# A change to a kernel

A Trainium2 kernel in Tile. Each change is traced through the code before it is run; then its result is given, and at the end why.

## The inputs

From the reference program:

~~~python
D_MODEL = 1024
BATCH = 1
SEQ = 256
DEPTH = 2
DEC_BATCH = 8
DEC_SEQ = 4
PAST_LEN = 2048
PAGE_SIZE = 128
EPS = 1e-6
N_MEM = 256
D_FF = 2816
DN_HEADS = 4
DN_DK = 128
DN_DV = 128
DN_CONV = 4
DN_CHUNK = 64
DN_QK_W = DN_HEADS * DN_DK
DN_V_W = DN_HEADS * DN_DV
DN_CONV_W = 2 * DN_QK_W + DN_V_W
SC_WIDTH = 512
SC_CONV = 3
MLA_HEADS = 8
MLA_Q_RANK = 256
MLA_KV_RANK = 256
MLA_NOPE = 64
MLA_ROPE = 32
MLA_V = 64
MLA_QK_HD = MLA_NOPE + MLA_ROPE
ROPE_THETA = 10000.0
Q_BLOCK = 128
MEM_HEADS = 4
MEM_HD = 128
MEM_W = MEM_HEADS * MEM_HD
N_BRANCH = 4
IN_SIZES = (DN_CONV_W, DN_V_W, DN_HEADS, DN_HEADS, SC_WIDTH, SC_WIDTH, SC_WIDTH,
            MLA_Q_RANK, MLA_KV_RANK, MLA_ROPE, MEM_W, N_BRANCH * D_MODEL)
N_IN = (DN_CONV_W + DN_V_W + 2 * DN_HEADS + 3 * SC_WIDTH + MLA_Q_RANK + MLA_KV_RANK
        + MLA_ROPE + MEM_W + N_BRANCH * D_MODEL)
kernel_name = 'hybrid_deltanet_conv_mla_memory_macaron_step'
F32 = jnp.float32
~~~

The reference program's inputs, by name, type and shape:

~~~text
x_prompt: float32 [1, 256, 1024]
x_sample: float32 [8, 4, 1024]
state_dn_S: float32 [2, 8, 4, 128, 128]
state_dn_conv: float32 [2, 8, 3, 1536]
state_sc_conv: float32 [2, 8, 2, 512]
cache_mla_ckv: float32 [2, 160, 128, 256]
cache_mla_krope: float32 [2, 160, 128, 32]
cache_mem_k: float32 [2, 8, 256, 4, 128]
cache_mem_v: float32 [2, 8, 256, 4, 128]
page_table: int32 [8, 16]
mem_prompt: float32 [1, 256, 1024]
ffn1_norm: float32 [2, 1024]
ffn1_w_gu: float32 [2, 1024, 5632]
ffn1_w_down: float32 [2, 2816, 1024]
mix_norm: float32 [2, 1024]
w_in: float32 [2, 1024, 8744]
dn_conv_w: float32 [2, 4, 1536]
dn_A_log: float32 [2, 4]
dn_dt_bias: float32 [2, 4]
dn_norm: float32 [2, 128]
dn_w_out: float32 [2, 512, 1024]
sc_conv_w: float32 [2, 3, 512]
sc_w_out: float32 [2, 512, 1024]
mla_q_norm_a: float32 [2, 256]
mla_w_q_b: float32 [2, 256, 768]
mla_kv_norm_a: float32 [2, 256]
mla_w_kv_b: float32 [2, 256, 1024]
mla_q_norm: float32 [2, 96]
mla_k_norm: float32 [2, 96]
mla_w_out: float32 [2, 512, 1024]
mem_norm: float32 [2, 1024]
mem_w_kv: float32 [2, 1024, 1024]
mem_q_norm: float32 [2, 128]
mem_k_norm: float32 [2, 128]
mem_w_out: float32 [2, 512, 1024]
w_o: float32 [2, 1024, 1024]
ffn2_norm: float32 [2, 1024]
ffn2_w_gu: float32 [2, 1024, 5632]
ffn2_w_down: float32 [2, 2816, 1024]
~~~

## The kernel

This version passes the check below. Parts that the changes do not touch are left out, as marked.

~~~python
import numpy as np
import concourse.bass as bass
import concourse.tile as tile
from concourse import mybir
F32 = mybir.dt.float32
F32R = mybir.dt.float32r
BF16 = mybir.dt.bfloat16
I32 = mybir.dt.int32
AF = mybir.ActivationFunctionType
ALU = mybir.AluOpType
AX = mybir.AxisListType
PSUM = bass.MemoryType.PSUM
D, KD = 1024, 8
NFF = 22
TP, NB, TS = 256, 8, 4
NS = NB * TS
T = TP + NS
NH = 4
MH = 8
NPG = 16
EPS = 1e-6
BIG = 1.0e30
NCONV = 3 + TP + NB * 7
NSC = 2 + TP + NB * 6
RAW, SUB = 1024, 512
CONST_PARTS = [
    ("ident", 128), ("ones96", 128), ("ut64", 128), ("bo64", 128), ("ut4", 128), ("bo4", 128),
    ("newm", 32), ("repk", 128), ("repq", 128),
    ("blk4", 4), ("i32s", 32), ("bmp", 8), ("hm", 4), ("sel", 2), ("cs", T), ("kt", T), ("iota", 1), ("iota32", 1),
]
PAR_PARTS = [
    ("g_f1", 8), ("g_mix", 8), ("g_f2", 8), ("g_mem", 8), ("cw", 48), ("scw", 12), ("dng", 1), ("alog", 10),
    ("dtb", 10), ("qna", 2), ("kvna", 2), ("gq", 1), ("gk", 1), ("mqn", 1), ("mkn", 1),
]
def offsets(parts):
    out, n = {}, 0
    for name, w in parts:
        out[name] = (n, w)
        n += w
    return out, n
MASK_PARTS = [("lv", 768), ("bm", 256), ("mg64", 128), ("mg4", 128), ("causal", 256)]
CO, NCST = offsets(CONST_PARTS)
MO, NMSK = offsets(MASK_PARTS)
PO, NPAR = offsets(PAR_PARTS)
STEP_KEYS = {"mk": "memk", "di": "dnp", "mq": "mqp", "ml": "mlp"}
OUT_KEYS = {0: "dnout", 1: "scout", 2: "mlaout", 3: "memout"}
def weave(a, b, every=1):
    b = list(b)
    out = []
    for i, t in enumerate(a):
        out += t
        if i % every == every - 1 and b:
            out += b.pop(0)
    return out + [t for u in b for t in u]
def branch(br):
    u = [[("g", br, 0)]] + [[("g", br, m), ("y", br, m - 1)] for m in range(1, KD)]
    u[-1].append(("y", br, KD - 1))
    return u
def stage_ab():
    side = [[("mk", m)] for m in range(4)] + [[("mv",)]]
    side += [[("si", m, 0), ("si", m, 1)] if j == 0 else [("si", m, 2), ("sc", m)] for m in range(4) for j in range(2)]
    side += [[("kr",)], [("z", 0)], [("z", 1)]]
    mem = {1 + b: [("ms", b)] for b in range(NB)}
# ... lines 64 to 67 left out
    for t in range(14):
        a += [("di", t)] if t < 12 else []
        a += side.pop(0) if side and t else []
        a += [("dq", t - 3)] if 3 <= t < 11 else []
        a += [("dc", t - 2)] if t > 1 else []
        a += mem.get(t, [])
    tail = [[("mo", 2), ("mo", 3)], [("mh", 2)], [("mo", 4), ("mo", 5)], [("mh", 3)], [("mo", 6), ("mo", 7)]]
    return a + weave(side, tail)
def stage_c():
    a = [("ml", 0), ("ml", 1), ("qn",), ("ml", 2), ("ml", 3), ("kn",), ("z", 2), ("z", 3), ("g", 3, 0), ("dg",)]
    chain = [[("q", h), ("q", h + 1)] + [("qh", h - 2), ("qh", h - 1)] * (h > 0) for h in range(0, MH, 2)]
    chain += [[("kw",), ("qh", 6), ("qh", 7)], [("k", 0), ("k", 1), ("kh", 0), ("kh", 1)]]
    chain += [[("kh", 2), ("kh", 3), ("k", 2), ("k", 3)], [("kh", h) for h in range(4, MH)] + [("sp",)]]
    for h0 in (0, 4):
        chain += [[("a", h0)], [("b", h0, 0)], [("b", h0, 2)]]
    fill = branch(3)[1:] + branch(1)
    return a + weave(chain, fill)
# ... lines 85 to 102 left out
STAGE_AB, STAGE_C, STAGE_D = stage_ab(), stage_c(), stage_d()
def stream_plan():
    p = []
    def mats(key, ms, K=KD):
        for m in ms:
            p.extend((key, k, m) for k in range(K))
    def ffn(a, b):
        for j in range(NFF):
            mats(a, (j, NFF + j))
        mats(b, range(KD), NFF)
# ... lines 113 to 140 left out
class Stream:
    def __init__(self, nc, raw_pool, split_pool, dram, plan, ahead=3, raw_ahead=3):
        self.nc, self.rp, self.sp, self.dram, self.plan = nc, raw_pool, split_pool, dram, plan
        self.pos = self.n_sub = self.n_raw = 0
        self.ahead, self.raw_ahead = ahead, raw_ahead
        self.raw, self.sub = {}, {}
        self.total_raw = dram.shape[0]
    def load(self, upto):
        while self.n_raw < min(upto, self.total_raw):
            t = self.rp.tile([128, RAW], F32, tag="raw", name="wraw")
            self.nc.sync.dma_start(t, self.dram[self.n_raw])
            self.raw[self.n_raw] = t
            self.n_raw += 1
    def split(self, upto):
        nc = self.nc
        per = RAW // SUB
        while self.n_sub < min(upto, per * self.total_raw):
# ... lines 158 to 160 left out
            h = self.sp.tile([128, SUB], F32R, tag="wh", name="wh")
            lo = self.sp.tile([128, SUB], F32R, tag="wl", name="wl")
# ... lines 163 to 169 left out
    def take(self, key, k, m, n=1):
        want = self.plan[self.pos % len(self.plan)]
        assert want == (key, k, m), (want, key, k, m)
        s, c = divmod(self.pos, SUB // 128)
        assert (c + n) * 128 <= SUB
        self.split(s + 1 + self.ahead)
        self.pos += n
        h, lo = self.sub[s]
        return h[:, c * 128:(c + n) * 128], lo[:, c * 128:(c + n) * 128]
def program(tc, I, O):
    nc = tc.nc
    depth = I["par"].shape[0]
    TT, STT, TS_, MMUL = nc.vector.tensor_tensor, nc.vector.scalar_tensor_tensor, nc.vector.tensor_scalar, nc.tensor.matmul
    def pool(name, side="left", space=None, bufs=1):
        kw = dict(name=name, bufs=bufs, reuse_waits="tile")
        if space is not None:
            kw["space"] = space
        else:
            kw["side"] = side
        return tc.alloc_tile_pool(**kw)
    def mk(p, shape, name, dt=F32, bufs=None):
        kw = {} if bufs is None else {"bufs": bufs}
        return p.tile(shape, dt, tag=name, name=name, **kw)
    base = pool("base")
# ... lines 194 to 200 left out
    def M(name):
        o, w = MO[name]
        return msk[:, o:o + w]
    def C(name, a=None, b=None):
        o, w = CO[name]
        return cst[:, o + (a or 0):o + (w if b is None else b)]
    ident = C("ident")
    ones, eps = mk(base, [128, 128], "ones"), mk(base, [128, 2], "eps")
    nc.gpsimd.memset(ones, 1.0)
    nc.gpsimd.memset(eps[:, 0:1], EPS)
    nc.gpsimd.memset(eps[:, 1:2], 128 * EPS)
    eps_of = {EPS: 0, 128 * EPS: 1}
    x = mk(base, [128, KD, T], "x")
    W = Stream(nc, wraw, wsp, I["w"], stream_plan())
    def bc(ap, n):
        return ap.unsqueeze(len(ap.shape)).to_broadcast(list(ap.shape) + [n])
    def bcm(ap, n):
        s = list(ap.shape)
        return ap.unsqueeze(1).to_broadcast([s[0], n] + s[1:])
    def ax(shape, name="axp"):
        return psa.tile(shape, F32, tag="ax", name=name)
    def acc_bank(shape):
        return psb.tile(shape, F32, tag="acc", name="accp")
    def mul(out, a, b):
        TT(out=out, in0=a, in1=b, op=ALU.mult)
    def add(out, a, b):
        TT(out=out, in0=a, in1=b, op=ALU.add)
    def act(out, in_, f, **kw):
        nc.scalar.activation(out=out, in_=in_, func=f, **kw)
    def rsqrt(out, in_, scale, e, tmp):
        act(tmp, in_, AF.Ln, scale=scale, bias=eps[:in_.shape[0], eps_of[e]:eps_of[e] + 1])
        act(out, tmp, AF.Exp, scale=-0.5)
    def sigmoid_(t, in_):
        act(t, in_, AF.Exp, scale=-1.0)
        TS_(out=t, in0=t, scalar1=1.0e18, scalar2=None, op0=ALU.min)
        act(t, t, AF.Ln, bias=1.0)
        act(t, t, AF.Exp, scale=-1.0)
    def split(hi, lo, src):
        nc.scalar.copy(hi, src)
        TT(out=lo, in0=src, in1=hi.bitcast(F32), op=ALU.subtract)
    def mm3(ps, wh, wl, xh, xl, first, last):
        MMUL(ps, wh, xh, start=first, stop=False)
        MMUL(ps, wh, xl, start=False, stop=False)
        MMUL(ps, wl, xh, start=False, stop=last)
    def proj(key, m, K, xh, xl, n=T):
        ps = psm.tile([128, n], F32, tag="mm", name="mmps")
        for k in range(K):
            wh, wl = W.take(key, k, m)
            mm3(ps, wh, wl, xh[:, k, :], xl[:, k, :], k == 0, k == K - 1)
        return ps
    par_t = {}
    def load_par(l):
        if l < depth and l not in par_t:
            par_t[l] = mk(base, [128, NPAR], "par", bufs=2)
            nc.sync.dma_start(par_t[l], I["par"][l])
    def P(l, name, a=None, b=None):
        o, w = PO[name]
        return par_t[l][:, o + (a or 0):o + (w if b is None else b)]
    class Norm:
        def __init__(self, l, gain):
            self.l, self.g = l, gain
            self.hi = mk(base, [128, KD, T], "xh", F32R)
            self.lo = mk(base, [128, KD, T], "xl", F32R)
            self.acc = mk(base, [128, T], "nacc")
        def tile(self, m):
            g = P(self.l, self.g, m, m + 1)
            act(self.hi[:, m, :], x[:, m, :], AF.Copy, scale=g)
            STT(out=self.lo[:, m, :], in0=x[:, m, :], scalar=g, in1=self.hi[:, m, :].bitcast(F32),
                op0=ALU.mult, op1=ALU.subtract)
            if m == 0:
                act(self.acc, x[:, m, :], AF.Square)
            else:
                sq = mk(base, [128, T], "nsq", bufs=2)
                act(sq, x[:, m, :], AF.Square)
                add(self.acc, self.acc, sq)
        def finish(self):
            ps = ax([128, T])
            MMUL(ps, ones, self.acc, start=True, stop=True)
            t = mk(base, [128, T], "nsq", bufs=2)
            self.r = mk(base, [128, T], "nr", bufs=2)
            rsqrt(self.r, ps, 1.0 / D, EPS, t)
            return self
    def ffn(n, ka, kb, nxt):
# ... lines 284 to 298 left out
        for m in range(KD):
            ps = proj(kb, m, NFF, ah, al)
            STT(out=x[:, m, :], in0=ps, scalar=0.5, in1=x[:, m, :], op0=ALU.mult, op1=ALU.add)
            if nxt is not None:
                nxt.tile(m)
# ... lines 304 to 306 left out
    def mix(l, n, nxt):
# ... lines 308 to 312 left out
        pr, ss = slice(0, TP), slice(TP, T)
        def s288(name="t", bufs=4):
            return mk(mp, [128, T], name, bufs=bufs)
        def bo_pair(branch):
            bos[branch] = (mk(mp, [128, 4, T], "boh", F32R, bufs=2), mk(mp, [128, 4, T], "bol", F32R, bufs=2))
        def bo_put(branch, src, h, sl):
            hi, lo = bos[branch]
            split(hi[:, h, sl], lo[:, h, sl], src)
        def ppl(ps):
            return ps[:, :TP], ps[:, TP:T].rearrange("p (b t) -> p b t", t=TS)
        def small(p, name, w, bufs=2, parts=128):
            return mk(p, [parts, w], name, bufs=bufs)
        def rms(dst, src, gain, scale, eps, sq, t2):
            act(sq, src, AF.Square)
            ps = ax([128, sq.shape[1]])
            MMUL(ps, ones, sq, start=True, stop=True)
            rsqrt(sq, ps, scale, eps, t2)
            STT(out=dst, in0=src, scalar=gain, in1=sq, op0=ALU.mult, op1=ALU.mult)
        def gate(branch, m):
            g = gates_[branch, m] = s288("gt", 3)
            mul(g, proj("gate", branch * KD + m, KD, n.hi, n.lo), r)
            sigmoid_(g, g)
        def merge(branch, m):
            py = proj(OUT_KEYS[branch], m, 4, *bos[branch])
            g = gates_.pop((branch, m))
            if m not in started:
                started.add(m)
                mul(merged[:, m, :], py, g)
            else:
                mul(g, py, g)
                nc.gpsimd.tensor_tensor(out=merged[:, m, :], in0=merged[:, m, :], in1=g, op=ALU.add)
        def run(steps, handlers):
            for t in steps:
                handlers[t[0]](*t[1:])
        H = {"g": gate, "y": merge}
        dn = pool("dn", side="right")
        qk = mk(dn, [128, 2, NH, T], "qk")
# ... lines 350 to 366 left out
        bm = M("bm").rearrange("p (b j) -> p b j", b=NB)
# ... lines 368 to 393 left out
        def mem_k(m):
            mul(mK[:, m, :], proj("memk", m, KD, mh, ml, 256), rm)
            rms(mK[:, m, :], mK[:, m, :], P(l, "mkn"), 1.0 / 128, EPS, s288()[:, 0:256], s288()[:, 0:256])
            if m == 3:
                nc.sync.dma_start(O["mem_k"][l], mK)
        def mem_v():
            pv = [ax([128, 512]) for _ in range(2)]
            for k in range(KD):
                wh, wl = W.take("memv", k, 0, 4)
                for mt in range(2):
                    sl = slice(mt * 128, (mt + 1) * 128)
                    mm3(pv[mt], mh[:, k, sl], ml[:, k, sl], wh, wl, k == 0, k == KD - 1)
            for mt in range(2):
                act(mV[:, mt, :], pv[mt], AF.Copy, scale=rmt[:, mt:mt + 1])
            nc.sync.dma_start(O["mem_v"][l], mV)
            mw.release()
# ... lines 410 to 438 left out
        def dn_norm(m):
            g, i = divmod(m, 4)
            dst, sq = qk[:, 1 - g, i, :], held.pop(("sq", m))
            ps = ax([128, T])
            MMUL(ps, ones, sq, start=True, stop=True)
            rsqrt(sq, ps, 128.0 if g == 0 else 1.0, 128 * EPS if g == 0 else EPS, s288())
            mul(dst, dst, sq)
        def kr_in():
            mul(kab, proj("krab", 0, KD, n.hi, n.lo), r)
        def mem_q(m):
            mul(mq[:, m, :], proj("mqp", m, KD, n.hi, n.lo), r)
            rms(mq[:, m, :], mq[:, m, :], P(l, "mqn"), 1.0, 128 * EPS, s288(), s288())
# ... lines 451 to 472 left out
        def mem_scores(b):
            if b == 0:
                held["pss"] = acc_bank([128, 256])
            kc = mk(me, [128, NH, 256], "kc", bufs=2)
            nc.sync.dma_start(kc, I["mem_k"][l, b])
            qm = mk(me, [128, NH, NS], "qm", bufs=2)
            mul(qm, mq[:, :, TP:T], bcm(bm[:, b, :], NH))
            for h in range(NH):
                MMUL(held["pss"][32 * h:32 * h + 32, :], qm[:, h, :], kc[:, h, :], start=b == 0, stop=b == NB - 1)
# ... lines 482 to 536 left out
        def sc_conv(m):
            ub, t = held.pop(("ub", m)), held.pop(("sb", m))
            y = mk(sc, [128, NSC], "scy", bufs=2)
            TS_(out=y[:, :NO2], in0=ub[:, 0:NO2], scalar1=P(l, "scw", m, m + 1), scalar2=None, op0=ALU.mult)
            for j in range(1, 3):
                STT(out=y[:, :NO2], in0=ub[:, j:j + NO2], scalar=P(l, "scw", 4 * j + m, 4 * j + m + 1),
                    in1=y[:, :NO2], op0=ALU.mult, op1=ALU.add)
            ta, tb = ppl(t)
            nc.gpsimd.tensor_tensor(out=ta, in0=y[:, :TP], in1=ta, op=ALU.mult)
            nc.gpsimd.tensor_tensor(out=tb, in0=y[:, 2 + TP:].rearrange("p (b t) -> p b t", t=6)[:, :, :TS], in1=tb,
                                    op=ALU.mult)
            bo_put(1, t, m, slice(0, T))
        def z_in(m):
            mul(zs[:, m, :], proj("dnp", 12 + m, KD, n.hi, n.lo), r)
            e = s288()
            sigmoid_(e, zs[:, m, :])
            mul(zs[:, m, :], zs[:, m, :], e)
# ... lines 554 to 585 left out
        V = mk(pp, [128, 2, 512], "V")
        def mla_in(m):
            mul((cq, ckv)[m // 2][:, m % 2, :], proj("mlp", m, KD, n.hi, n.lo), r)
        def norm256(x_, gain, hi, lo):
            ps = ax([128, T])
            for k in range(2):
                sq = s288()
                act(sq, x_[:, k, :], AF.Square)
                MMUL(ps, ones, sq, start=k == 0, stop=k == 1)
            t, t2 = s288(), s288()
            rsqrt(t, ps, 1.0 / 256, EPS, t2)
            for k in range(2):
                STT(out=x_[:, k, :], in0=x_[:, k, :], scalar=P(l, gain, k, k + 1), in1=t, op0=ALU.mult,
                    op1=ALU.mult)
            split(hi, lo, x_)
        def q_norm():
            norm256(cq, "qna", cqh, cql)
        def kv_norm():
            norm256(ckv, "kvna", ckh, ckl)
            nc.sync.dma_start(O["ckv"][l], ckv)
            t = s288()
            mul(t, kab, C("kt"))
            ps = ax([128, T])
            MMUL(ps, C("repk"), t, start=True, stop=True)
            nc.scalar.copy(krr, ps)
            nc.sync.dma_start(O["krope"][l], krr[0:32, :])
        def head_norm(sq):
            p2, t2 = ax([128, T]), mk(pp, [128, T], "ht", bufs=2)
            MMUL(p2, C("ones96"), sq, start=True, stop=True)
            rsqrt(sq, p2, 1.0 / 96, EPS, t2)
        def q_head(h):
            ps = proj("qb", h, 2, cqh, cql)
            held["q", h] = mk(pp, [128, T], "hs", bufs=4)
            act(held["q", h], ps, AF.Square)
            nc.vector.tensor_copy(qp[:, h, :], ps)
        def q_head_norm(h):
            sq = held.pop(("q", h))
            head_norm(sq)
            STT(out=qp[:, h, :], in0=qp[:, h, :], scalar=gqk, in1=sq, op0=ALU.mult, op1=ALU.mult)
            nc.gpsimd.tensor_tensor(out=qp[:, h, :], in0=qp[:, h, :], in1=C("cs"), op=ALU.mult)
# ... lines 626 to 639 left out
        def k_pair(hp):
            ps = psm.tile([128, T], F32, tag="mm", name="mmps")
            c0 = 16 + (hp % 2) * 128
            for k in range(2):
                mm3(ps, mvh[:, k, hp // 2, c0:c0 + 128], mvl[:, k, hp // 2, c0:c0 + 128], ckh[:, k, :], ckl[:, k, :],
                    k == 0, k == 1)
            for i in range(2):
                nc.scalar.copy(kk_[0:64, 2 * hp + i, :], ps[64 * i:64 * i + 64, :])
            for h in (2 * hp, 2 * hp + 1):
                held["k", h] = mk(pp, [128, T], "hs", bufs=4)
                act(held["k", h], kk_[:, h, :], AF.Square)
        def k_head_norm(h):
            sq = held.pop(("k", h))
            head_norm(sq)
            mul(kk_[:, h, :], kk_[:, h, :], sq)
# ... lines 655 to 675 left out
        def softmax_rows(ps, nh, w):
            sm_ = mk(pp, [128, nh, w], "psm", bufs=2)
            add(sm_, ps, bcm(M("causal")[:, 256 - w:256], nh))
            mxx, rs = small(pp, "pmx", 4), small(pp, "prs", 4)
            nc.vector.tensor_reduce(out=mxx[:, :nh], in_=sm_, axis=AX.X, op=ALU.max)
            TS_(out=mxx[:, :nh], in0=mxx[:, :nh], scalar1=-1.0, scalar2=None, op0=ALU.mult)
            for i in range(nh):
                act(sm_[:, i, :], sm_[:, i, :], AF.Exp, bias=mxx[:, i:i + 1], accum_out=rs[:, i:i + 1])
            nc.vector.reciprocal(rs[:, :nh], rs[:, :nh])
            mul(sm_, sm_, bc(rs[:, :nh], w))
            return sm_
        def attn_first(h0):
            if 2 not in bos:
                bo_pair(2)
            ps = ax([128, 4, 128])
            for i in range(4):
                MMUL(ps[:, i, :], qp[:, h0 + i, 0:128], kk_[:, h0 + i, 0:128], start=True, stop=True)
            s0 = softmax_rows(ps, 4, 128)
            p0 = ax([128, 4, 128])
            for i in range(4):
                nc.tensor.transpose(p0[:, i, :], s0[:, i, :], ident)
            held["pt0"], held["pt1"] = mk(pp, [128, 4, 256], "pT0"), mk(pp, [128, 4, 128], "pT1")
            nc.scalar.copy(held["pt0"][:, :, 0:128], p0)
        def attn_second(h0, i0):
            pt0, pt1 = held["pt0"], held["pt1"]
            ps = ax([128, 2, 256])
# ... lines 702 to 718 left out
        gc, egc, ekd, be = (mk(gp, [128, w], nm) for nm, w in (("gc", 20), ("egc", 10), ("ekd", 10), ("be", 10)))
        def dn_gates():
            gs = mk(gp, [128, 10, 2], "gs")
            nc.vector.memset(gs, 0.0)
            for tt in range(2):
                ps = ax([128, 128])
                nc.tensor.transpose(ps, kab[:, tt * 128:(tt + 1) * 128], ident)
                nc.vector.tensor_copy(gs[:, tt * 4:(tt + 1) * 4, :].rearrange("p h c -> p c h"),
                                      ps[:, 64:128].rearrange("p (c j) -> p c j", j=32)[:, :, 0:4])
            abm = mk(gp, [128, NH, NS], "abm")
            mul(abm, bcm(kab[:, TP:T], NH), bc(C("hm"), NS))
            ps = ax([128, 2])
            MMUL(ps, abm.rearrange("p h j -> p (h j)"), C("sel"), start=True, stop=True)
# ... lines 732 to 734 left out
            TS_(out=mx, in0=ap_, scalar1=0.0, scalar2=None, op0=ALU.max)
            STT(out=na, in0=ap_, scalar=-1.0, in1=ap_, op0=ALU.mult, op1=ALU.min)
            act(z, na, AF.Exp)
            TS_(out=s1, in0=z, scalar1=2.0, scalar2=None, op0=ALU.add)
# ... lines 739 to 742 left out
            for c in (13, 11, 9, 7, 5, 3):
                STT(out=pl, in0=pl, scalar=1.0 / c, in1=s2, op0=ALU.add, op1=ALU.mult)
            STT(out=pl, in0=pl, scalar=1.0, in1=s1, op0=ALU.add, op1=ALU.mult)
            STT(out=pl, in0=pl, scalar=2.0, in1=mx, op0=ALU.mult, op1=ALU.add)
            act(g_, P(l, "alog"), AF.Exp)
            STT(out=g_, in0=pl, scalar=-1.0, in1=g_, op0=ALU.mult, op1=ALU.mult)
            act(be, gs[:, :, 1], AF.Exp, scale=-1.0)
            TS_(out=be, in0=be, scalar1=1.0e30, scalar2=1.0, op0=ALU.min, op1=ALU.add)
            nc.vector.reciprocal(be, be)
            ps = ax([128, 20])
            MMUL(ps[:, 0:8], C("ut64"), g_[:, 0:8], start=True, stop=True)
            MMUL(ps[:, 8:10], C("ut4"), g_[:, 8:10], start=True, stop=True)
            MMUL(ps[:, 10:18], C("bo64"), g_[:, 0:8], start=True, stop=True)
            MMUL(ps[:, 18:20], C("bo4"), g_[:, 8:10], start=True, stop=True)
            nc.vector.tensor_copy(gc, ps)
            act(egc, gc[:, 0:10], AF.Exp)
            TT(out=ekd, in0=gc[:, 10:20], in1=gc[:, 0:10], op=ALU.subtract)
            act(ekd, ekd, AF.Exp)
        run(STAGE_C, {**H, "ml": mla_in, "qn": q_norm, "kn": kv_norm, "q": q_head, "kw": kv_weights, "k": k_pair, "qh": q_head_norm, "kh": k_head_norm,
                      "sp": sample_parts, "a": attn_first, "b": attn_second, "z": z_in, "dg": dn_gates})
        pp.release()
        sa = pool("samp")
        lv = M("lv").rearrange("p (s j) -> p s j", s=6)
        def blocks(cp, nh, kAP, rhsAP, vAP, i0, mg, levels, o):
            def t3(name, bufs=1):
                return mk(cp, [128, nh, 128], name, bufs=bufs)
            R = ax([128, nh, 128])
            for h in range(nh):
                MMUL(R[:, h, :], gc[:, i0 + h:i0 + h + 1].to_broadcast([128, 128]), ident, start=True, stop=True)
            gam = t3("ba")
            for h in range(nh):
                STT(out=gam[:, h, :], in0=R[:, h, :], scalar=gc[:, i0 + h:i0 + h + 1], in1=mg, op0=ALU.subtract,
                    op1=ALU.add)
            act(gam, gam, AF.Exp)
            eR = o["eR"] = t3("bb")
            act(eR, R, AF.Exp)
            yield
            aqk = o["aqk"] = t3("bc")
            BT = t3("bd")
            for h0 in range(0, nh, 2):
                k2 = min(2, nh)
                ps = ax([128, k2, 2, 128])
                for h in range(k2):
                    MMUL(ps[:, h].rearrange("p c j -> p (c j)"), kAP(h0 + h), rhsAP(h0 + h), start=True, stop=True)
                for h in range(k2):
                    STT(out=BT[:, h0 + h, :], in0=ps[:, h, 0, :], scalar=be[:, i0 + h0 + h:i0 + h0 + h + 1],
                        in1=gam[:, h0 + h, :], op0=ALU.mult, op1=ALU.mult)
                mul(aqk[:, h0:h0 + k2, :], ps[:, :, 1, :], gam[:, h0:h0 + k2, :])
                yield
            idb = bcm(ident, nh)
            Tm = t3("bf")
            U = o["U"] = t3("bg")
            for s in range(levels):
                N = t3("be", 2)
                (nc.vector if s == 0 else nc.gpsimd).tensor_tensor(out=N, in0=BT, in1=bcm(lv[:, s, :], nh), op=ALU.mult)
                P1p = ax([128, nh, 128])
                for h in range(nh):
                    MMUL(P1p[:, h, :], N[:, h, :], ident if s == 0 else Tm[:, h, :], start=True, stop=True)
                if s == 0:
                    TT(out=Tm, in0=idb, in1=P1p, op=ALU.subtract)
                    TT(out=U, in0=idb, in1=N, op=ALU.subtract)
                    yield
                    continue
                P1 = t3("bh")
                nc.scalar.copy(P1, P1p)
                yield
                if s < levels - 1:
                    Z = ax([128, nh, 128])
                    for h in range(nh):
                        MMUL(Z[:, h, :], U[:, h, :], P1[:, h, :], start=True, stop=True)
                    TT(out=Tm, in0=Tm, in1=Z, op=ALU.subtract)
                Zt = ax([128, nh, 128])
                for h in range(nh):
                    MMUL(Zt[:, h, :], P1[:, h, :], U[:, h, :], start=True, stop=True)
                TT(out=U, in0=U, in1=Zt, op=ALU.subtract)
                yield
            ps = ax([128, nh, 128])
            for h in range(nh):
                nc.tensor.transpose(ps[:, h, :], kAP(h), ident)
            kg, kd = t3("be", 2), t3("bd")
            o["kd"] = kd
            mul(kg, ps, bc(egc[:, i0:i0 + nh], 128))
            mul(kd, ps, bc(ekd[:, i0:i0 + nh], 128))
            yield
            ps = ax([128, nh, 128])
            for h in range(nh):
                nc.tensor.transpose(ps[:, h, :], vAP(h), ident)
            vt = o["vt"] = t3("bf")
            nc.scalar.copy(vt, ps)
            yield
            ps = ax([128, nh, 128])
            for h in range(nh):
                MMUL(ps[:, h, :], kg[:, h, :], U[:, h, :], start=True, stop=True)
            nW = o["nW"] = t3("bh")
            act(nW, ps, AF.Copy, scale=-1.0)
            yield
        def delta():
            cp = pool("core", side="right")
            S = mk(cp, [128, NH, 128], "S")
            for tt in range(2):
                tk = slice(tt * 128, (tt + 1) * 128)
                o = {}
                yield from blocks(cp, NH, lambda h: qk[:, 0, h, tk], lambda h: qk[:, :, h, tk],
                                  lambda h: vf[:, h, tk], 4 * tt, M("mg64"), 6, o)
                mul(qk[:, 1, :, tk], qk[:, 1, :, tk], o["eR"])
                vn = mk(cp, [128, NH, 128], "ba")
                for rr in range(2):
                    first = tt == 0 and rr == 0
                    sl = slice(64 * rr, 64 * rr + 64)
                    tok = slice(tt * 128 + 64 * rr, tt * 128 + 64 * rr + 64)
                    pv_ = ax([128, NH, 128])
                    for h in range(NH):
                        MMUL(pv_[sl, h, :], o["U"][sl, h, sl], o["vt"][sl, h, :], start=True, stop=first)
                        if not first:
                            MMUL(pv_[sl, h, :], o["nW"][:, h, sl], S[:, h, :], start=False, stop=True)
                    mul(vn[sl], pv_[sl], bc(be[sl, 4 * tt:4 * tt + 4], 128))
                    yield
                    po = ax([128, NH, 64])
                    for h in range(NH):
                        if not first:
                            MMUL(po[:, h, :], S[:, h, :], qk[:, 1, h, tok], start=True, stop=False)
                        MMUL(po[:, h, :], vn[sl, h, :], o["aqk"][sl, h, sl], start=first, stop=True)
                    nc.scalar.copy(vf[:, :, tok], po)
                    pS = ax([128, NH, 128])
                    for h in range(NH):
                        MMUL(pS[:, h, :], o["kd"][sl, h, :], vn[sl, h, :], start=True, stop=True)
                    if first:
                        nc.scalar.copy(S, pS)
                    else:
                        e = 64 * rr + 63
                        for h in range(NH):
                            STT(out=S[:, h, :], in0=S[:, h, :], scalar=o["eR"][:, h, e:e + 1], in1=pS[:, h, :],
                                op0=ALU.mult, op1=ALU.add)
                    yield
            nc.sync.dma_start(O["p_S"][l], S)
            cp.release()
            cp = pool("cores", side="right")
            ksm, vsm = mk(cp, [128, NH, NS], "ksm"), mk(cp, [128, NH, NS], "vsm")
            nc.gpsimd.tensor_copy(ksm, qk[:, 0, :, ss])
            nc.gpsimd.tensor_copy(vsm, vf[:, :, ss])
            ksf, vsf = ksm.rearrange("p h j -> p (h j)"), vsm.rearrange("p h j -> p (h j)")
            o = {}
            yield from blocks(cp, 1, lambda h: ksf, lambda h: qk[:, :, :, ss], lambda h: vsf, 8, M("mg4"), 2, o)
            eRs = o["eR"][:, 0, :]
            wq = mk(cp, [128, NH * NB, 2, TS], "wq")
            nc.vector.tensor_copy(wq[:, :, 0, :], o["nW"].rearrange("p o (g t) -> p (o g) t", t=TS))
            mul(wq[:, :, 1, :].rearrange("p (h b) t -> p h b t", h=NH),
                qk[:, 1, :, ss].rearrange("p h (b t) -> p h b t", t=TS),
                eRs.rearrange("p (h b t) -> p h b t", h=NH, t=TS))
            uT = mk(cp, [128, NH * NB, TS], "uT")
            ps = ax([128, 128])
            MMUL(ps, o["vt"][:, 0, :], o["U"][:, 0, :], start=True, stop=True)
            nc.scalar.copy(uT.rearrange("p g t -> p (g t)"), ps)
            yield
            ws = mk(cp, [128, NH * NB, TS], "ws")
            vns = mk(cp, [128, 128], "vns")
            for h in range(NH):
                S0 = mk(cp, [128, NB, 128], "S0", bufs=2)
                nc.sync.dma_start(S0, I["dn_S"][l, h])
                gs_ = slice(h * NB, (h + 1) * NB)
                rows = slice(32 * h, 32 * h + 32)
                pws = ax([128, NB, 2, TS])
                for b in range(NB):
                    MMUL(pws[:, b].rearrange("p c t -> p (c t)"), S0[:, b, :],
                         wq[:, h * NB + b].rearrange("p c t -> p (c t)"), start=True, stop=True)
                add(uT[:, gs_, :], uT[:, gs_, :], pws[:, :, 0, :])
                nc.scalar.copy(ws[:, gs_, :], pws[:, :, 1, :])
                yield
                pvn = ax([128, 128])
                MMUL(pvn[rows, :], uT[:, gs_, :].rearrange("p g t -> p (g t)"), ident, start=True, stop=True)
                act(vns[rows, :], pvn[rows, :], AF.Copy, scale=be[rows, 8:9])
                yield
                po = ax([128, NS])
                MMUL(po, vns[rows, :], o["aqk"][rows, 0, rows], start=True, stop=True)
                add(vf[:, h, ss], po, ws[:, gs_, :].rearrange("p b t -> p (b t)"))
                for q in range(2):
                    vx = mk(cp, [128, 4, 128], "vx", bufs=2)
                    mul(vx[rows], bcm(vns[rows, :], 4), bc(C("bmp")[rows, 4 * q:4 * q + 4], 128))
                    pS = ax([128, 4, 128])
                    MMUL(pS.rearrange("p b j -> p (b j)"), o["kd"][rows, 0, :], vx[rows].rearrange("p b j -> p (b j)"),
                         start=True, stop=True)
                    for i in range(4):
                        b = 4 * q + i
                        e = h * NS + b * TS + TS - 1
                        STT(out=S0[:, b, :], in0=S0[:, b, :], scalar=eRs[:, e:e + 1], in1=pS[:, i, :],
                            op0=ALU.mult, op1=ALU.add)
                    yield
                nc.sync.dma_start(O["s_S"][l, h], S0)
            bo_pair(0)
            for h in range(NH):
                sq = s288()
                rms(sq, vf[:, h, :], P(l, "dng"), 1.0 / 128, EPS, sq, s288())
                mul(sq, sq, zs[:, h, :])
                bo_put(0, sq, h, slice(0, T))
                yield
            cp.release()
            gp.release()
            dn.release()
        core = delta()
        def dn_step(k=1):
            for _ in range(k):
                if next(core, 0) == 0:
                    break
        def gather(dst, src, ix):
            nc.gpsimd.indirect_dma_start(out=dst, out_offset=None, in_=src,
                                         in_offset=bass.IndirectOffsetOnAxis(ap=ix, axis=0))
        def page_start(b):
            q0 = 0 if b % 2 == 0 else 272
            qsrc = qe[:, :, :, b * TS:(b + 1) * TS].rearrange("p r (a h) t -> p (r a) h t", a=2)
            hv = mvh[:, :, :, q0:q0 + 16].rearrange("p r a (h t) -> p (r a) h t", t=TS)
            lo = mvl[:, :, :, q0:q0 + 16].rearrange("p r a (h t) -> p (r a) h t", t=TS)
            split(hv, lo, qsrc)
            qbd = mk(sa, [128, 4, 32], "qbd", bufs=2)
            mul(qbd, bcm(qr[:, b].rearrange("p h t -> p (h t)"), 4), bc(C("blk4"), 32))
            st[b] = (mk(sa, [128, NPG, 32], "s", bufs=2), mk(sa, [128, NPG, MH], "ssum", bufs=2),
                     mk(sa, [128, NPG], "kr2", bufs=2), qbd)
        def pages(b, i):
# ... lines 960 to 976 left out
            for j in range(2):
                pg = i * 2 + j
                sq = mk(sa, [128, 2, 256], "sq", bufs=2)
                for a in range(2):
                    ps = psm.tile([128, 272], F32, tag="mm", name="pgps")
# ... lines 982 to 1024 left out
        def load_page(dst, pg):
            ld, (page,) = nc.values_load_multi_w_load_instructions(
                pti[0:1, pg:pg + 1], engines=[mybir.EngineType.SP], min_val=0, max_val=n_phys - 1)
            if len(loads) > 3:
                tc.add_manual_dep(ld[0].ins, loads[-4].ins.name, mybir.DependencyInfo(
                    mybir.DependencyClass.NoSync, mybir.DependencyReason.DATA), reason="registers")
            loads.append(nc.sync.dma_start(dst, I["cn"][l, bass.ds(page, 1), :, :].rearrange("o p c -> (o p) c")))
# ... lines 1032 to 1061 left out
        def gate8(m):
            if m == 0:
                held["sgp"] = pool("sg8", side="right")
                held["sg"] = mk(held["sgp"], [128, KD, T], "sg")
            g = gates_[2, m] = held["sg"][:, m, :]
            mul(g, proj("gate", 2 * KD + m, KD, n.hi, n.lo), r)
            sigmoid_(g, g)
        def mla_out():
            po = ax([128, 4, NS])
            for h in range(MH):
                rsl = slice(64 * (h % 2), 64 * (h % 2) + 64)
                for rt in range(2):
                    MMUL(po[rsl, h // 2, :], wuv[:, rt, h * 64:(h + 1) * 64], pcT[:, rt, h, :], start=rt == 0,
                         stop=rt == 1)
            bo_put(2, po, slice(0, 4), ss)
# ... lines 1077 to 1086 left out
        for m in range(KD):
            ps = psm.tile([128, T], F32, tag="mm", name="mmps")
# ... lines 1089 to 1093 left out
            nxt.tile(m)
# ... lines 1095 to 1102 left out
    for m in range(KD):
        n.tile(m)
# ... lines 1105 to 1107 left out
    pti = mk(base, [128, NB * NPG], "pti", I32)
    nc.sync.dma_start(pti, I["pt"].rearrange("(o n) -> o n", o=1).to_broadcast([128, NB * NPG]))
    pt4 = mk(base, [128, NB * 4], "pt4")
    pt4t = mk(base, [128, NB * 4, 4], "xs")
    TT(out=pt4t, in0=pti.rearrange("p (q j) -> p q j", j=4), in1=C("blk4").unsqueeze(1).to_broadcast([128, NB * 4, 4]),
       op=ALU.mult)
    nc.vector.tensor_reduce(out=pt4, in_=pt4t, axis=AX.X, op=ALU.add)
    n.finish()
    for l in range(depth):
# ... lines 1117 to 1122 left out
        n3.finish()
        n = Norm(l + 1, "g_f1") if l + 1 < depth else None
        ffn(n3, "gu2", "down2", n)
        if n is not None:
            n.finish()
    for p in (psb, psa, psm, wsp, wraw, base):
        p.release()
def constants():
    c = {k: np.zeros((128, w), np.float32) for k, w in CONST_PARTS + MASK_PARTS}
    i = np.arange(128)
    r, q = i[:, None], i[None, :]
    c["ident"][:] = np.eye(128)
    c["ones96"][:96] = 1
    for n in (64, 4):
        same = r // n == q // n
        c[f"ut{n}"][:] = same & (r <= q)
        c[f"bo{n}"][:] = same
        c[f"mg{n}"][:] = np.where(same & (r <= q), 0.0, -BIG)
    for s in range(6):
        w = 1 << s
        m = (r // (2 * w) == q // (2 * w)) & ((r // w) % 2 == 0) & ((q // w) % 2 == 1)
        c["lv"][:, s * 128:(s + 1) * 128] = m
    c["causal"][:, 128:] = np.where(q <= r, 0.0, -BIG)
    j = np.arange(NS)
    kb, kt = np.divmod(j[:, None], TS)
    qb, qt = np.divmod(j[None, :], TS)
    c["newm"][:NS] = np.where((kb == qb) & (kt <= qt), 0.0, -BIG)
    c["repk"][:64] = (r[:64] % 32) == (q % 32)
    c["repq"][64:] = (r[64:] % 32) == (q % 32)
    c["blk4"][:] = (i[:, None] // 32) == np.arange(4)
    c["i32s"][:] = (i[:, None] % 32) == j
    c["bm"][:] = ((j // TS)[None, :] == np.arange(NB)[:, None]).reshape(1, -1)
    c["bmp"][:] = ((i[:, None] % 32) // TS) == np.arange(NB)
    for h in range(NH):
        c["hm"][64 + h, h] = c["hm"][96 + h, h] = 1
    c["sel"][64:68, 0] = 1
    c["sel"][96:100, 1] = 1
    pos = np.concatenate([np.arange(TP), np.tile(NPG * 128 + np.arange(TS), NB)]).astype(np.float32)
    inv = np.float32(10000.0) ** (-np.arange(16, dtype=np.float32) / np.float32(16))
    ang = (pos[None, :] * inv[:, None]).astype(np.float32)
    cos, sin = np.cos(ang), np.sin(ang)
# ... lines 1164 to 1169 left out
    import ml_dtypes
    masks = np.concatenate([c[k] for k, _ in MASK_PARTS], 1).astype(ml_dtypes.bfloat16)
    return np.concatenate([c[k] for k, _ in CONST_PARTS], 1), masks
def layout(a):
    depth = a["ffn1_norm"].shape[0]
    f = {}
    def fm(v):
        v = v.reshape(-1, v.shape[-1]).T
        return v.reshape(v.shape[0] // 128, 128, -1).transpose(1, 0, 2)
# ... lines 1179 to 1186 left out
    for l in range(depth):
# ... lines 1188 to 1210 left out
        for k, v in (("alog", "dn_A_log"), ("dtb", "dn_dt_bias")):
            p[k][:, 0:8] = np.tile(a[v][l], 2)
# ... lines 1213 to 1215 left out
        par.append(np.concatenate([p[k] for k, _ in PAR_PARTS], 1))
# ... lines 1217 to 1237 left out
def out_shapes(depth):
    return dict(y=(128, KD, T), dn_conv=(depth, 128, 12, 27), sc_conv=(depth, 128, 4, 18), mem_k=(depth, 128, NH, 256),
                mem_v=(depth, 128, 2, 512), p_S=(depth, 128, NH, 128), s_S=(depth, NH, 128, NB, 128),
                krope=(depth, 32, T), ckv=(depth, 128, 2, T))
# ... lines 1242 to 1255 left out
    return tuple(np.ascontiguousarray(v) for v in res)
def kernel(**inputs):
# ... lines 1258 to 1262 left out
    I = {k: nc.dram_tensor(f"in_{k}", v.shape, mybir.dt.from_np(v.dtype), kind="ExternalInput").ap()
         for k, v in a.items()}
    O = {k: nc.dram_tensor(f"out_{k}", s, F32, kind="ExternalOutput").ap() for k, s in out_shapes(depth).items()}
# ... lines 1266 to 1270 left out
~~~

## The check

Each version is built for the chip and then run in the instruction-level simulator with its race detector on. The run must end, and the outputs must be finite and agree with the reference within bounds. A version can fail by a data race, a semaphore race, a deadlock, NaN or inf, wrong values, a read of memory that it has not written, or a refusal by the build. The simulator fills memory that was never written with NaN and refuses most reads of bytes that still belong to an earlier tile. Tile gives a tile its slot at its first write; tiles of one tag take their slots in the order in which the code first writes them, while other ready work may be reordered; a deadlock over slots is found when the kernel is built. The race detector takes semaphore waits and drains, with what follows from them, as order. Queue order serves between TensorE's matmuls and transposes, except in the row-tile case below; on another engine it does not order a compute instruction's write after an earlier compute instruction's read, whatever the distance. It also counts as data races, when nothing orders them, two engines on one PSUM bank and 32-partition quadrant, reads included; two matmuls from different row tiles of one tiling mode into one bank and quadrant; and two Pool instructions in which different Q7 cores both read or both write the same 16 partitions, the cores being counted from each operand's start partition. A wait on an engine's compute instruction covers its earlier compute instructions. Most reads of SBUF or PSUM bytes last written under another tensor's name are refused, padding included.

## Change 1, to the kernel above

~~~diff
--- before.py
+++ after.py
@@ -24,7 +24,7 @@
 NSC = 2 + TP + NB * 6
 RAW, SUB = 1024, 512
 CONST_PARTS = [
-    ("ident", 128), ("ones96", 128), ("ut64", 128), ("bo64", 128), ("ut4", 128), ("bo4", 128),
+    ("ident", 128), ("identc", 64), ("ones96", 128), ("ut64", 128), ("bo64", 128), ("ut4", 128), ("bo4", 128),
     ("newm", 32), ("repk", 128), ("repq", 128),
     ("blk4", 4), ("i32s", 32), ("bmp", 8), ("hm", 4), ("sel", 2), ("cs", T), ("kt", T), ("iota", 1), ("iota32", 1),
 ]
@@ -38,7 +38,7 @@
         out[name] = (n, w)
         n += w
     return out, n
-MASK_PARTS = [("lv", 768), ("bm", 256), ("mg64", 128), ("mg4", 128), ("causal", 256)]
+MASK_PARTS = [("lv", 384), ("bm", 256), ("mg64", 64), ("mg4", 64), ("causal", 256)]
 CO, NCST = offsets(CONST_PARTS)
 MO, NMSK = offsets(MASK_PARTS)
 PO, NPAR = offsets(PAR_PARTS)
@@ -204,7 +204,7 @@
     def C(name, a=None, b=None):
         o, w = CO[name]
         return cst[:, o + (a or 0):o + (w if b is None else b)]
-    ident = C("ident")
+    ident, identc = C("ident"), C("identc")
     ones, eps = mk(base, [128, 128], "ones"), mk(base, [128, 2], "eps")
     nc.gpsimd.memset(ones, 1.0)
     nc.gpsimd.memset(eps[:, 0:1], EPS)
@@ -763,63 +763,67 @@
         pp.release()
         sa = pool("samp")
         lv = M("lv").rearrange("p (s j) -> p s j", s=6)
+        halves = (slice(0, 64), slice(64, 128))
         def blocks(cp, nh, kAP, rhsAP, vAP, i0, mg, levels, o):
-            def t3(name, bufs=1):
-                return mk(cp, [128, nh, 128], name, bufs=bufs)
-            R = ax([128, nh, 128])
+            def t3(name, w=64, bufs=1):
+                return mk(cp, [128, nh, w], name, bufs=bufs)
+            def chunks(dst, lhs, rhs):
+                for h in range(nh):
+                    for sl in halves:
+                        MMUL(dst[sl, h, :], lhs[sl, h, :], rhs[sl, :] if rhs is identc else rhs[sl, h, :], start=True,
+                             stop=True)
+            R, Rc = ax([128, nh, 128]), ax([128, nh, 64])
             for h in range(nh):
-                MMUL(R[:, h, :], gc[:, i0 + h:i0 + h + 1].to_broadcast([128, 128]), ident, start=True, stop=True)
-            gam = t3("ba")
+                col = gc[:, i0 + h:i0 + h + 1]
+                MMUL(R[:, h, :], col.to_broadcast([128, 128]), ident, start=True, stop=True)
+                for sl in halves:
+                    MMUL(Rc[sl, h, :], col[sl].to_broadcast([64, 64]), identc[sl, :], start=True, stop=True)
+            gam = t3("p1")
             for h in range(nh):
-                STT(out=gam[:, h, :], in0=R[:, h, :], scalar=gc[:, i0 + h:i0 + h + 1], in1=mg, op0=ALU.subtract,
+                STT(out=gam[:, h, :], in0=Rc[:, h, :], scalar=gc[:, i0 + h:i0 + h + 1], in1=mg, op0=ALU.subtract,
                     op1=ALU.add)
             act(gam, gam, AF.Exp)
-            eR = o["eR"] = t3("bb")
+            eR = o["eR"] = t3("bb", 128)
             act(eR, R, AF.Exp)
             yield
             aqk = o["aqk"] = t3("bc")
-            BT = t3("bd")
-            for h0 in range(0, nh, 2):
-                k2 = min(2, nh)
-                ps = ax([128, k2, 2, 128])
-                for h in range(k2):
-                    MMUL(ps[:, h].rearrange("p c j -> p (c j)"), kAP(h0 + h), rhsAP(h0 + h), start=True, stop=True)
-                for h in range(k2):
-                    STT(out=BT[:, h0 + h, :], in0=ps[:, h, 0, :], scalar=be[:, i0 + h0 + h:i0 + h0 + h + 1],
-                        in1=gam[:, h0 + h, :], op0=ALU.mult, op1=ALU.mult)
-                mul(aqk[:, h0:h0 + k2, :], ps[:, :, 1, :], gam[:, h0:h0 + k2, :])
-                yield
-            idb = bcm(ident, nh)
-            Tm = t3("bf")
+            BT = t3("bt")
+            ps = ax([128, nh, 2, 64])
+            for h in range(nh):
+                for sl in halves:
+                    MMUL(ps[sl, h].rearrange("p c j -> p (c j)"), kAP(h, sl), rhsAP(h, sl), start=True, stop=True)
+            for h in range(nh):
+                STT(out=BT[:, h, :], in0=ps[:, h, 0, :], scalar=be[:, i0 + h:i0 + h + 1], in1=gam[:, h, :],
+                    op0=ALU.mult, op1=ALU.mult)
+            mul(aqk, ps[:, :, 1, :], gam)
+            yield
+            idb = bcm(identc, nh)
+            Tm = t3("tm")
             U = o["U"] = t3("bg")
             for s in range(levels):
-                N = t3("be", 2)
+                N = t3("bn", bufs=2)
                 (nc.vector if s == 0 else nc.gpsimd).tensor_tensor(out=N, in0=BT, in1=bcm(lv[:, s, :], nh), op=ALU.mult)
-                P1p = ax([128, nh, 128])
-                for h in range(nh):
-                    MMUL(P1p[:, h, :], N[:, h, :], ident if s == 0 else Tm[:, h, :], start=True, stop=True)
+                P1p = ax([128, nh, 64])
+                chunks(P1p, N, identc if s == 0 else Tm)
                 if s == 0:
                     TT(out=Tm, in0=idb, in1=P1p, op=ALU.subtract)
                     TT(out=U, in0=idb, in1=N, op=ALU.subtract)
                     yield
                     continue
-                P1 = t3("bh")
+                P1 = t3("p1")
                 nc.scalar.copy(P1, P1p)
                 yield
+                Zt = ax([128, 2, nh, 64])
                 if s < levels - 1:
-                    Z = ax([128, nh, 128])
-                    for h in range(nh):
-                        MMUL(Z[:, h, :], U[:, h, :], P1[:, h, :], start=True, stop=True)
-                    TT(out=Tm, in0=Tm, in1=Z, op=ALU.subtract)
-                Zt = ax([128, nh, 128])
-                for h in range(nh):
-                    MMUL(Zt[:, h, :], P1[:, h, :], U[:, h, :], start=True, stop=True)
-                TT(out=U, in0=U, in1=Zt, op=ALU.subtract)
+                    chunks(Zt[:, 0], U, P1)
+                    TT(out=Tm, in0=Tm, in1=Zt[:, 0], op=ALU.subtract)
+                chunks(Zt[:, 1], P1, U)
+                TT(out=U, in0=U, in1=Zt[:, 1], op=ALU.subtract)
                 yield
             ps = ax([128, nh, 128])
             for h in range(nh):
-                nc.tensor.transpose(ps[:, h, :], kAP(h), ident)
-            kg, kd = t3("be", 2), t3("bd")
+                nc.tensor.transpose(ps[:, h, :], kAP(h, slice(0, 128)), ident)
+            kg, kd = t3("be", 128), t3("bd", 128)
             o["kd"] = kd
             mul(kg, ps, bc(egc[:, i0:i0 + nh], 128))
             mul(kd, ps, bc(ekd[:, i0:i0 + nh], 128))
@@ -827,13 +831,14 @@
             ps = ax([128, nh, 128])
             for h in range(nh):
                 nc.tensor.transpose(ps[:, h, :], vAP(h), ident)
-            vt = o["vt"] = t3("bf")
+            vt = o["vt"] = t3("bf", 128)
             nc.scalar.copy(vt, ps)
             yield
             ps = ax([128, nh, 128])
             for h in range(nh):
-                MMUL(ps[:, h, :], kg[:, h, :], U[:, h, :], start=True, stop=True)
-            nW = o["nW"] = t3("bh")
+                for sl in halves:
+                    MMUL(ps[:, h, sl], kg[sl, h, :], U[sl, h, :], start=True, stop=True)
+            nW = o["nW"] = t3("bh", 128)
             act(nW, ps, AF.Copy, scale=-1.0)
             yield
         def delta():
@@ -842,17 +847,19 @@
             for tt in range(2):
                 tk = slice(tt * 128, (tt + 1) * 128)
                 o = {}
-                yield from blocks(cp, NH, lambda h: qk[:, 0, h, tk], lambda h: qk[:, :, h, tk],
+                t0 = tt * 128
+                yield from blocks(cp, NH, lambda h, sl: qk[:, 0, h, t0 + sl.start:t0 + sl.stop],
+                                  lambda h, sl: qk[:, :, h, t0 + sl.start:t0 + sl.stop],
                                   lambda h: vf[:, h, tk], 4 * tt, M("mg64"), 6, o)
                 mul(qk[:, 1, :, tk], qk[:, 1, :, tk], o["eR"])
-                vn = mk(cp, [128, NH, 128], "ba")
+                vn = mk(cp, [128, NH, 128], "be")
                 for rr in range(2):
                     first = tt == 0 and rr == 0
                     sl = slice(64 * rr, 64 * rr + 64)
                     tok = slice(tt * 128 + 64 * rr, tt * 128 + 64 * rr + 64)
                     pv_ = ax([128, NH, 128])
                     for h in range(NH):
-                        MMUL(pv_[sl, h, :], o["U"][sl, h, sl], o["vt"][sl, h, :], start=True, stop=first)
+                        MMUL(pv_[sl, h, :], o["U"][sl, h, :], o["vt"][sl, h, :], start=True, stop=first)
                         if not first:
                             MMUL(pv_[sl, h, :], o["nW"][:, h, sl], S[:, h, :], start=False, stop=True)
                     mul(vn[sl], pv_[sl], bc(be[sl, 4 * tt:4 * tt + 4], 128))
@@ -861,7 +868,7 @@
                     for h in range(NH):
                         if not first:
                             MMUL(po[:, h, :], S[:, h, :], qk[:, 1, h, tok], start=True, stop=False)
-                        MMUL(po[:, h, :], vn[sl, h, :], o["aqk"][sl, h, sl], start=first, stop=True)
+                        MMUL(po[:, h, :], vn[sl, h, :], o["aqk"][sl, h, :], start=first, stop=True)
                     nc.scalar.copy(vf[:, :, tok], po)
                     pS = ax([128, NH, 128])
                     for h in range(NH):
@@ -882,7 +889,8 @@
             nc.gpsimd.tensor_copy(vsm, vf[:, :, ss])
             ksf, vsf = ksm.rearrange("p h j -> p (h j)"), vsm.rearrange("p h j -> p (h j)")
             o = {}
-            yield from blocks(cp, 1, lambda h: ksf, lambda h: qk[:, :, :, ss], lambda h: vsf, 8, M("mg4"), 2, o)
+            yield from blocks(cp, 1, lambda h, sl: ksf[:, sl],
+                              lambda h, sl: qk[:, :, sl.start // NS:sl.stop // NS, ss], lambda h: vsf, 8, M("mg4"), 2, o)
             eRs = o["eR"][:, 0, :]
             wq = mk(cp, [128, NH * NB, 2, TS], "wq")
             nc.vector.tensor_copy(wq[:, :, 0, :], o["nW"].rearrange("p o (g t) -> p (o g) t", t=TS))
@@ -891,7 +899,8 @@
                 eRs.rearrange("p (h b t) -> p h b t", h=NH, t=TS))
             uT = mk(cp, [128, NH * NB, TS], "uT")
             ps = ax([128, 128])
-            MMUL(ps, o["vt"][:, 0, :], o["U"][:, 0, :], start=True, stop=True)
+            for sl in halves:
+                MMUL(ps[:, sl], o["vt"][sl, 0, :], o["U"][sl, 0, :], start=True, stop=True)
             nc.scalar.copy(uT.rearrange("p g t -> p (g t)"), ps)
             yield
             ws = mk(cp, [128, NH * NB, TS], "ws")
@@ -913,7 +922,8 @@
                 act(vns[rows, :], pvn[rows, :], AF.Copy, scale=be[rows, 8:9])
                 yield
                 po = ax([128, NS])
-                MMUL(po, vns[rows, :], o["aqk"][rows, 0, rows], start=True, stop=True)
+                cols = slice(32 * (h % 2), 32 * (h % 2) + 32)
+                MMUL(po, vns[rows, :], o["aqk"][rows, 0, cols], start=True, stop=True)
                 add(vf[:, h, ss], po, ws[:, gs_, :].rearrange("p b t -> p (b t)"))
                 for q in range(2):
                     vx = mk(cp, [128, 4, 128], "vx", bufs=2)
@@ -1137,11 +1147,15 @@
         same = r // n == q // n
         c[f"ut{n}"][:] = same & (r <= q)
         c[f"bo{n}"][:] = same
-        c[f"mg{n}"][:] = np.where(same & (r <= q), 0.0, -BIG)
+    r, q = r % 64, np.arange(64)[None, :]
+    c["identc"][:] = r == q
+    for n in (64, 4):
+        c[f"mg{n}"][:] = np.where((r // n == q // n) & (r <= q), 0.0, -BIG)
     for s in range(6):
         w = 1 << s
         m = (r // (2 * w) == q // (2 * w)) & ((r // w) % 2 == 0) & ((q // w) % 2 == 1)
-        c["lv"][:, s * 128:(s + 1) * 128] = m
+        c["lv"][:, s * 64:(s + 1) * 64] = m
+    r, q = i[:, None], i[None, :]
     c["causal"][:, 128:] = np.where(q <= r, 0.0, -BIG)
     j = np.arange(NS)
     kb, kt = np.divmod(j[:, None], TS)
~~~

### Trace

**Step 1. The hunks, in order.**
- `CONST_PARTS` gains `identc` (64 columns); the later offsets in `cst` shift by 64.
- `MASK_PARTS`: `lv` goes from 768 to 384, `mg64` and `mg4` from 128 to 64.
- `identc = C("identc")` is a new name.
- `blocks`: `t3` defaults to width 64. `chunks` issues two matmuls per head, on `halves` 0:64 and 64:128. A new PSUM tile `Rc` has tag `ax`. New SBUF tags are `p1`, `bt`, `tm`, `bn`. `Z` and `Zt` merge into one `[128, 2, nh, 64]` tile.
- The `nW` matmul splits into `ps[:, h, sl]` per half.
- `delta`: the lambdas take `sl`; `vn` moves to tag `be` with one slot; `U` and `aqk` are read as `[sl, h, :]`.
- The sample call slices `ksf` and the heads of `qk` by half.
- The `uT` matmul splits into `ps[:, sl]` per half.
- `po` reads `aqk[rows, 0, cols]`.
- `constants`: `identc`, `mg` and `lv` are built from `r % 64`, and `r, q` are restored afterwards.

**Step 2. Constants.** `ut` and `bo` are filled before `r, q = r % 64, np.arange(64)[None, :]`, so they keep 128 columns. `identc`, `mg` and `lv` get `[128, 64]` arrays: 6 × 64 = 384 matches `("lv", 384)`. At s = 5, w = 32, the mask pairs rows 0:32 with columns 32:64 of each chunk, as the old diagonal block did. `r, q = i[:, None], i[None, :]` precedes `causal`, `repk` and `repq`. The load of `cst` and `msk` is left out; `C` and `M` index by `CO` and `MO`, which follow the lists.

**Step 3. Which row tiles do the half matmuls use?** The Trainium skill's page "TensorE: Matmul & The Clock Gate" states that the row position of a matmul follows the start partition of its SBUF operands and the column position follows the start partition of its PSUM output. It also states that matmuls in different row groups run concurrently. A K = 64 matmul on `[0:64]` is row tile 0, and one on `[64:128]` is row tile 64. The check excludes queue order across row tiles and counts two such matmuls of one tiling mode into one bank and quadrant as a race. Each split therefore needs its output quadrants listed.

**Step 4. `Rc`.** `MMUL(Rc[sl, h, :], col[sl].to_broadcast([64, 64]), identc[sl, :], ...)`: half 0 is row tile 0 and writes partitions 0:64 (quadrants 0, 1); half 1 is row tile 64 and writes quadrants 2, 3. For h = 0, 1 and 3, quadrants 0 and 1 receive only row tile 0, so the two tiles never meet. The value `Rc[p, h, j]` is `gc` at token 64·half + j, the old diagonal block. `R` (2048 bytes per partition) and `Rc` (1024) are both live and are separate tiles; VectorE reads `Rc`, ScalarE reads `R`. The slot count of `psa` is left out; `pv = [ax([128, 512]) for _ in range(2)]` shows two live `ax` tiles already.

**Step 5. Scores and levels.** `MMUL(ps[sl, h]..., kAP(h, sl), rhsAP(h, sl))` contracts over all 128 partitions, so only the column tile differs; 4 × 2 × 64 × 4 = 2048 bytes fill one bank. In `chunks`, `dst[sl, h, :]`, `lhs[sl, h, :]` and `rhs[sl]` share `sl`, which gives the same disjoint quadrants as in step 4. Every matmul has `start=True, stop=True`, so clearing the written-bits costs no partial sum.
Does the shared `Zt` bank put TensorE beside VectorE? `chunks(Zt[:, 1], P1, U)` writes the bank that `TT(... in1=Zt[:, 0])` reads. Both belong to one tile, and Tile serializes two engines on one bank within a tensor. At s = 5 only `Zt[:, 1]` is written, and only it is read.

**Step 6. Tags.** `p1` (one slot): `gam` is last read by `mul(aqk, ps[:, :, 1, :], gam)`, before `P1` is written at s = 1; each `P1` is consumed within its level. `be` (one slot): `kg` is last read by the `nW` matmuls, `vn` is first written by `mul(vn[sl], ...)` later, and its last reader, the `pS` matmul at rr = 1, precedes `kg` of tt = 1. Each release depends only on earlier code, so no slot cycle forms. Per partition at nh = 4, the old tags took 9 × 2 KiB = 18 KiB; the new take 7 × 1 KiB plus 5 × 2 KiB = 17 KiB.

**Step 7. `nW`.** The line is `MMUL(ps[:, h, sl], kg[sl, h, :], U[sl, h, :], start=True, stop=True)`, with `ps = ax([128, nh, 128])`, one 2048-byte bank.
- h = 0, half 0: K = 64, M = 128, row tile 0, all four quadrants, columns 0:64.
- h = 0, half 1: same shape, row tile 64, all four quadrants, columns 64:128.
- h = 3 repeats this at columns 384:448 and 448:512.

Does anything order the pair? They are adjacent on TensorE. The second needs `kg` and `U`, written by VectorE before the first starts: `kg` by one `mul` over all partitions, `U` by the last `TT`. Neither operand depends on the first matmul, so no wait covers it. Tile gives two TensorE instructions queue order only. The Trainium skill's page "PSUM — Partial Sum Buffer" states that different row tiles may not access one bank at the same time, that software must synchronize them, and that disjoint columns of a bank and quadrant still collide. The earlier version had a single K = 128 matmul per head here. This is a race in the check's terms, first at tt = 0, h = 0 of layer 0.

**Step 8. The rest of the prompt loop.** `o["U"][sl, h, :]` and `o["aqk"][sl, h, :]` are the 64 × 64 blocks formerly cut by `[sl, h, sl]`. `pv_`, `po` and `pS` are fresh tiles per rr, and the K = 64 matmuls into each use one `sl`.

**Step 9. The sample path.** `sl.start // NS : sl.stop // NS` gives heads 0:2 and 2:4, so N = 2 × 2 × 32 = 128, matching `ps[sl, h]`. For h = 2, rows 64:96 lie in half 1 at columns 0:32, and h = 3 takes 32:64, which `cols` yields. `MMUL(ps[:, sl], o["vt"][sl, 0, :], o["U"][sl, 0, :])` again sends row tiles 0 and 64, back to back, into all four quadrants of one bank: a second instance of step 7, and the sample `nW` is a third.

**Step 10. Weighing.** The values and shapes agree with the old diagonal blocks, the space shrinks, and the printed lines show no slot cycle or illegal operand. The fault certain on every schedule is the unordered pair of row tiles in the `nW` matmul of step 7, reached in the first `blocks` call; the `uT` pair follows later. The forecast is a data race on that PSUM bank.

Verdict before the run: it fails with a data race (chance of passing: 7 in 100).

### Result

The version failed with a data race.

~~~text
PsumBankConflict: PSUM bank conflict (core 0): PE WRITE(axp_7383) and the earlier PE WRITE(axp_7383) both use PSUM bank 6, partitions 0-31, and nothing orders them: the earlier instruction is PE instruction #3888 and engine PE is only synchronized with PE instructions through #3863. PSUM collision: two Tensor Engine matmuls from different row tiles (stationary operands at SBUF partitions 0 and 64, tiling mode 64x128) write the same PSUM bank quadrant (partitions 0-127 and 0-127) without ordering. The PE array runs different row tiles of one tiling mode concurrently; on trn2 this is NRT error 1004 (PSUM_COLLISION) at 4 or more fp32 columns per matmul and silently wrong sums at 1-2 columns.
Prior Instruction I-7384 :  PE Matmult wait:S[DVE_49]>=851 out=[dt.float32@axp_7383_set:[[512, 128], [1, 64]]] in=[dt.float32@bg_6863_set:[[256, 64], [1, 64]], dt.float32@be_7314_set:[[512, 64], [1, 128]]] start_tensor_calc=True stop_tensor_calc=True tile_size=(64, 128) tile_position=(0, 0) 
Current Instruction I-7385 :  PE Matmult out=[dt.float32@axp_7383_set+64:[[512, 128], [1, 64]]] in=[dt.float32@bg_6863_set+16384:[[256, 64], [1, 64]], dt.float32@be_7314_set+32768:[[512, 64], [1, 128]]] start_tensor_calc=True stop_tensor_calc=True tile_size=(64, 128) tile_position=(64, 0) 
~~~

## Trying a fix

Step 7 found this fault: I-7384 and I-7385 are its `nW` pair at h = 0, columns 0 and 64 of `axp_7383`, bank 6, tile positions (0, 0) and (64, 0). Step 9's `uT` pair repeats it. Each half needs its own PSUM tile.

~~~diff
--- before.py
+++ after.py
@@ -835,10 +835,10 @@
             nc.scalar.copy(vt, ps)
             yield
-            ps = ax([128, nh, 128])
-            for h in range(nh):
-                for sl in halves:
-                    MMUL(ps[:, h, sl], kg[sl, h, :], U[sl, h, :], start=True, stop=True)
             nW = o["nW"] = t3("bh", 128)
-            act(nW, ps, AF.Copy, scale=-1.0)
+            for sl in halves:
+                ps = ax([128, nh, 64])
+                for h in range(nh):
+                    MMUL(ps[:, h, :], kg[sl, h, :], U[sl, h, :], start=True, stop=True)
+                act(nW[:, :, sl], ps, AF.Copy, scale=-1.0)
             yield
         def delta():
@@ -899,8 +899,8 @@
                 eRs.rearrange("p (h b t) -> p h b t", h=NH, t=TS))
             uT = mk(cp, [128, NH * NB, TS], "uT")
-            ps = ax([128, 128])
             for sl in halves:
-                MMUL(ps[:, sl], o["vt"][sl, 0, :], o["U"][sl, 0, :], start=True, stop=True)
-            nc.scalar.copy(uT.rearrange("p g t -> p (g t)"), ps)
+                ps = ax([128, 64])
+                MMUL(ps, o["vt"][sl, 0, :], o["U"][sl, 0, :], start=True, stop=True)
+                nc.scalar.copy(uT.rearrange("p g t -> p (g t)")[:, sl], ps)
             yield
             ws = mk(cp, [128, NH * NB, TS], "ws")
~~~

Each bank now receives one row tile per tile lifetime. Two live tiles never share a bank, and a reused slot waits for the ScalarE copy that read the earlier half. Each copy fills its own 64 columns, so `nW` and `uT` are complete. One more `ax` tile is taken at each place, but each is evacuated in turn, so no slot cycle follows. A fault hidden further along the sample path is the main risk; passing is likely. Chance of passing: 88 in 100.

The patched version passed the check.

The run confirms the patch, which was not run on a chip. It cures the fault: the halves of `nW` and `uT` now write separate PSUM tiles. It adds one ScalarE evacuation per place, two where there was one, and takes back no part of the change. The `uT` hunk was not tested alone. "Each bank now receives one row tile" holds at the two patched places; `Rc` and `chunks` still send both into one bank, in disjoint quadrants. "Each half needs its own PSUM tile" is stricter than the rule: a wait that orders the two row tiles would serve as well.

## Why change 1 failed

The Trainium skill's page "PSUM — Partial Sum Buffer" gives the deciding rule: matmuls of different row tiles of one tiling mode may not write one bank and quadrant unordered, even at disjoint columns. Before the change, one K = 128 matmul per head for `nW`, and a single one for `uT`, left no second row tile to collide. A chip would be harmed: at 64 fp32 columns per matmul, that page gives error 1004 from 4 columns up.

The trace in hindsight. The forecast of a data race was right, and step 7 decided it.

Step 2 rested on the left-out load of `cst` and `msk`, and step 4 on the left-out slot count of `psa`. The completed build and the patched version, whose hunks leave `R`, `Rc` and `Zt` unchanged, settle those doubts and step 5's shared `Zt` bank for the simulator, not for the chip. Step 9's `uT` race never showed in a run of its own, since the first run stopped at `nW` and the repair splits that tile too.

To carry over. When a K = 128 matmul is split into halves by operand partition, list the PSUM bank and quadrants that each half writes. Halves in different row tiles of one tiling mode that share even one quadrant of one bank race, also at disjoint columns, unless a wait or an explicit drain orders them. Separate PSUM tiles keep them in separate banks while both are live.
